# A change to a kernel

A Trainium2 kernel in Tile. Each change is traced through the code before it is run; then its result is given, and at the end why.

## The inputs

From the reference program:

~~~python
D_MODEL = 1024
BATCH = 1
SEQ = 1024
DEPTH = 2
CHUNK = 64
N_MIXERS = 2
N_RWKV = (DEPTH + 1) // 2
N_SSM = DEPTH // 2
RWKV_HEAD = 64
RWKV_HEADS = D_MODEL // RWKV_HEAD
DECAY_LORA = 64
AAA_LORA = 64
GATE_LORA = 160
GN_EPS = 64e-5
SSM_GROUP = 16
SSM_GROUPS = D_MODEL // SSM_GROUP
SSM_STATE = 64
D_FF = 4 * D_MODEL
DN_ALPHA = (2.0 * DEPTH) ** 0.25
DN_BETA = (8.0 * DEPTH) ** -0.25
LN_EPS = 1e-5
kernel_name = "rwkv7_s5_interleaved_deepnorm_trunk"
~~~

The reference program's inputs, by name, type and shape:

~~~text
x: float32 [1, 1024, 1024]
ln_g: float32 [4, 1024]
ln_b: float32 [4, 1024]
rw_mu: float32 [1, 6, 1024]
rw_w0: float32 [1, 1024]
rw_w1: float32 [1, 1024, 64]
rw_w2: float32 [1, 64, 1024]
rw_a0: float32 [1, 1024]
rw_a1: float32 [1, 1024, 64]
rw_a2: float32 [1, 64, 1024]
rw_g1: float32 [1, 1024, 160]
rw_g2: float32 [1, 160, 1024]
rw_k_k: float32 [1, 1024]
rw_k_a: float32 [1, 1024]
rw_r_k: float32 [1, 16, 64]
rw_wr: float32 [1, 1024, 1024]
rw_wk: float32 [1, 1024, 1024]
rw_wv: float32 [1, 1024, 1024]
rw_wo: float32 [1, 1024, 1024]
rw_lnx_g: float32 [1, 1024]
rw_lnx_b: float32 [1, 1024]
s5_a_re: float32 [1, 64, 64]
s5_a_im: float32 [1, 64, 64]
s5_log_dt: float32 [1, 64]
s5_b_re: float32 [1, 64, 64, 16]
s5_b_im: float32 [1, 64, 64, 16]
s5_c_re: float32 [1, 64, 16, 64]
s5_c_im: float32 [1, 64, 16, 64]
s5_d: float32 [1, 1024]
s5_w_glu: float32 [1, 1024, 2048]
mlp_w1: float32 [2, 1024, 4096]
mlp_w2: float32 [2, 4096, 1024]
~~~

## The kernel

This version passes the check below. Parts that the changes do not touch are left out, as marked.

~~~python
import math
from contextlib import ExitStack, contextmanager
import concourse.bass as bass
import concourse.tile as tile
from concourse import mybir
from concourse.masks import make_identity
F32 = mybir.dt.float32
F32R = mybir.dt.float32r
AF = mybir.ActivationFunctionType
ALU = mybir.AluOpType
AX = mybir.AxisListType
PSUM = bass.MemoryType.PSUM
DRAM = bass.MemoryType.DRAM
C = 1024
T = 1024
HT = 512
KT = 8
L = 64
KB2 = 2
INS1 = 12
INS2 = 13
VSH = (-1, 2, 2, 4, 64)
INS3 = 12
PACE = None
LN1R = -1
WO0R = 99000
S5R = 99500
LNG = (1, 3, 5)
LNT = (2, 5)
TB = 2
LN8R = 400000
MIXR = 100
W0B = 5
ARB = 5
GB = (2, 3, 4)
GV = True
AEN = (0, 0, 0, 0)
SEN = False
KBB = 2
KTB = 4
OB = 2
GTB = 1
LGB = 1
GWT = 'sq'
RK = (6000, 3000, 1000, 2500, 2000, 7000, 2600)
PB = 3
STB = 3
EB = (1, 1, 1, 1, (), 1)
GNG = (0, 0)
XM0 = False
G1L = True
WLG = (3, (), 0, 1)
STO = ()
STE = "scalar"
MIX0R = 1500
EVB = 4
LNU = (6,)
VM = ((0, 1, 3), (1, 3))
DECAY = math.exp(-0.5)
ALPHA = math.sqrt(2.0)
GN_EPS = 64e-5
LN_EPS = 1e-5
PV = ["mu0", "mu1", "mu2", "mu3", "mu4", "mu5", "w0", "a0", "k_k", "k_a", "r_k",
      "g0", "g1", "g2", "g3", "b0", "b1", "b2", "b3", "d"]
def trunk(ctx, tc, A):
    nc = tc.nc
    V, S, G, PE, SP = nc.vector, nc.scalar, nc.gpsimd, nc.tensor, nc.sync
    cp = ctx.enter_context(tc.tile_pool(name="cp", bufs=1))
    dr = ctx.enter_context(tc.tile_pool(name="dr", bufs=1, space=DRAM))
    wp = ctx.enter_context(tc.tile_pool(name="wp", bufs=3))
    ap = ctx.enter_context(tc.tile_pool(name="ap", bufs=1))
    tp = ctx.enter_context(tc.tile_pool(name="tp", bufs=2))
    pd = ctx.enter_context(tc.tile_pool(name="pd", bufs=3, space=PSUM))
    pl = ctx.enter_context(tc.tile_pool(name="pl", bufs=1, space=PSUM))
    pa = ctx.enter_context(tc.tile_pool(name="pa", bufs=2, space=PSUM))
    pc = ctx.enter_context(tc.tile_pool(name="pc", bufs=2, space=PSUM))
    @contextmanager
    def rank(base):
        keep = tc.cur_priority
        tc.cur_priority = base
        yield
        tc.cur_priority = keep
    kctx = ctx.enter_context(ExitStack())
    kp = kctx.enter_context(tc.tile_pool(name="kp", bufs=1))
    ident = cp.tile([128, 128], F32, name="ident")
    make_identity(nc, ident)
    pv = cp.tile([128, len(PV), KT], F32, name="pv")
    SP.dma_start(pv, A["pv"])
    pvh = kp.tile([128, 2, KT], F32, name="pvh")
    V.tensor_scalar(pvh, pv[:, 6:8], 0.5, None, op0=ALU.mult)
    kam = kp.tile([128, KT], F32, name="kam")
    V.tensor_scalar(kam, pv[:, PV.index("k_a")], -1.0, 1.0, op0=ALU.mult, op1=ALU.add)
    half = cp.tile([128, 1], F32, name="half")
    V.memset(half, 0.5)
    mum = kp.tile([128, 6, KT], F32, name="mum")
    V.tensor_scalar(mum, pv[:, 0:6], -1.0, 1.0, op0=ALU.mult, op1=ALU.add)
    def vec(n, k):
        i = PV.index(n)
        return pv[:, i, k : k + 1]
    ones_c = cp.tile([128, 128], F32, name="ones_c")
    V.memset(ones_c, 1.0 / C)
    hsel = kp.tile([128, 2], F32, name="hsel")
# ... lines 103 to 105 left out
    rksel = kp.tile([128, KT, 2], F32, name="rksel")
# ... lines 107 to 110 left out
    cmask = kp.tile([128, 8, L], F32, name="cmask")
    V.memset(cmask, 1.0)
    V.memset(cmask[:, :, 0:1], 0.0)
    sel = cp.tile([128, 2, 64], F32, name="sel")
    V.tensor_copy(sel, ident.rearrange("p (n e) -> p e n", e=2))
    mhalf = cp.tile([128, 64], F32, name="mhalf")
    V.memset(mhalf, -0.5)
    esum = kp.tile([128, 8], F32, name="esum")
    V.tensor_reduce(esum, ident.rearrange("p (b u) -> p b u", u=16), axis=AX.X, op=ALU.add)
    emask = kp.tile([128, 2], F32, name="emask")
    V.tensor_reduce(emask, esum.rearrange("p (b e) -> p e b", e=2), axis=AX.X, op=ALU.add)
    amask = kp.tile([128, 1, 2, L], F32, name="amask")
    V.memset(amask, 1.0)
    for p0 in (0, 64):
        for j, base in ((0, -1), (1, 0)):
# ... lines 126 to 129 left out
            )
    def split(src, hi, lo, e=None):
        S.copy(hi, src)
        (e or V).tensor_sub(lo, src, hi.bitcast(F32))
    def turn(out, x, idt, upper):
        if upper:
            PE.matmul(out, x, idt, start=True, stop=True)
        else:
            PE.transpose(out, x, idt)
    nw = [0]
    low = {}
    def wload(src, kt, n, key=None):
        step = 512 // n
        out = []
        for k0 in range(0, kt, step):
            kept = low.get((key, k0)) if key else None
            raw = wp.tile([128, step, n], F32, tag="wraw", name="wraw", bufs=2)
            SP.dma_start(raw, src[:, k0 : k0 + step])
            hi = wp.tile([128, step, n], F32R, tag="whi", name="whi")
            lo = wp.tile([128, step, n], F32R, tag="wlo", name="wlo")
            nw[0] += 1
            if kept is not None:
                SP.dma_start(lo.bitcast(F32).rearrange("p k n -> p (k n)"), kept)
                S.copy(hi, raw)
            else:
                split(raw, hi, lo, G if nw[0] % WLG[0] in WLG[1] and WLG[2] <= nw[0] < WLG[3] else V)
                if key:
                    low[key, k0] = dr.tile([128, 512], F32, name=f"low{len(low)}")
                    SP.dma_start(low[key, k0], lo.bitcast(F32).rearrange("p k n -> p (k n)"))
            out += [(hi[:, k], lo[:, k]) for k in range(step)]
        return out
    def inorder(prods):
        for x, y in zip(prods, prods[1:]):
            tc.add_manual_dep(y.ins, x.ins.name, mybir.DependencyInfo(
                mybir.DependencyClass.NoSync, mybir.DependencyReason.DATA), reason="order")
    bulk, hops = [], []
    ST = getattr(nc, STE)
    def mmb(p, w, x, **kw):
        bulk.append((PE.matmul(p, w, x, **kw).ins, x.shape[-1]))
    def mm3(p, whi, wlo, xh, xl, first, last):
        mmb(p, whi, xh, start=first, stop=False)
        mmb(p, whi, xl, start=False, stop=False)
        mmb(p, wlo, xh, start=False, stop=last)
    def pace(first, pauses, step):
        at, lim = 0, []
        for m, names in enumerate(hops):
            at += first if m == 0 else pauses[m - 1]
            for nm in names:
                lim.append((at, nm))
                at += step[m]
        done, j = 0, -1
        for ins, n in bulk:
            while j + 1 < len(lim) and lim[j + 1][0] <= done:
                j += 1
            if j >= 0 and done < at:
                tc.add_manual_dep(ins, lim[j][1], mybir.DependencyInfo(
                    mybir.DependencyClass.NoSync, mybir.DependencyReason.DATA), reason="pace")
            done += n
    def dense(p, w, xs):
        n = len(xs)
        for k in range(n):
            mm3(p, w[k][0], w[k][1], xs[k][0], xs[k][1], k == 0, k == n - 1)
    def optile(H, hl):
        if H == 1:
            return sp.tile([128, HT], F32R, tag="oB" + hl, name="oB" + hl, bufs=8)
        return ap.tile([128, HT], F32R, tag="oA" + hl, name="oA" + hl, bufs=8)
    def operand(src, H=0, e=None):
        h, l = optile(H, "h"), optile(H, "l")
        split(src, h, l, e)
        return h, l
    def psd():
        return pd.tile([128, HT], F32, tag="d", name="d")
    names = ["r", "k", "sg", "a", "g", "y"]
    scr = {n: dr.tile([C, T], F32, name="s_" + n) for n in names}
    scr["v"] = dr.tile([T, C], F32, name="s_v")
    carry_p = kp.tile([128, 3], F32, name="carry_p")
    pick = kp.tile([128, 2, 128], F32, name="pick")
# ... lines 207 to 209 left out
    def rwkv_proj(H):
        t0 = H * HT
        xs = []
        def wraw(nm, k0):
            w = wp.tile([128, 4, 128], F32, tag="wraw", name="wsc", bufs=2)
            SP.dma_start(w, A[nm][:, k0 : k0 + 4])
            return w
        first = []
        for k in range(KT):
            t = ap.tile([128, HT + 1], F32, tag="xs", name="xs", bufs=8)
            if H == 0:
                V.memset(t[:, 0:1], 0.0)
                SP.dma_start(t[:, 1:], A["xT"][k * 128 : (k + 1) * 128, 0:HT])
                if k == 0:
                    first = [wraw("wa1", k0) for k0 in (0, 4)]
            else:
                SP.dma_start(t, A["xT"][k * 128 : (k + 1) * 128, t0 - 1 : t0 + HT])
            xs.append(t)
        def spare(tag, n, bufs, pool=kp):
            t = pool.tile([128, n, HT], F32R, tag=tag, name="oS", bufs=bufs)
            return [t[:, k] for k in range(n)]
        def spare0():
            t = spare("vsa", 2, 2) + spare("vsa", 2, 2)
            for _ in range(4):
                t += spare("kbt", 1, KTB)
            t += [stash[:, k, l] for k in (1, 2, 3) for l in range(2)]
            t += spare("o", 1, OB) + spare("o", 1, OB)
            return [(t[2 * k], t[2 * k + 1]) for k in range(KT)]
        def mixes(j, dst=None):
            for k in range(KT):
                m = tp.tile([128, HT], F32, tag="m", name="m")
# ... lines 241 to 243 left out
                else:
                    m2 = tp.tile([128, HT], F32, tag="ev", name="m2", bufs=EVB)
# ... lines 246 to 264 left out
        def scaled(nm, parts):
            p = psd()
            n = 128 // len(parts)
            for k0 in range(0, KT, 4):
# ... lines 269 to 272 left out
                hi = wp.tile([128, 4, 128], F32R, tag="whi", name="whi")
                lo = wp.tile([128, 4, 128], F32R, tag="wlo", name="wlo")
# ... lines 275 to 278 left out
        def shifted(nm, ci, js):
            p1 = scaled(nm, [mum[:, j] for j in js])
            p2 = scaled(nm, [pv[:, j] for j in js])
            e = tp.tile([128, HT], F32, tag="ev", name="e2", bufs=EVB)
            S.copy(e, p2)
            hd = tp.tile([128, HT], F32, tag="ev", name="hd", bufs=EVB)
# ... lines 285 to 291 left out
        def half_sigmoid(t):
            S.activation(t, t, AF.Identity, bias=half, scale=0.5)
        hd = shifted("wa1", 0, (1, 4))
        S.activation(hd[0:64], hd[0:64], AF.Tanh)
        if H == 0:
            stash = ap.tile([128, 2 * KB2, 2, HT], F32R, tag="q", name="stash", bufs=1)
# ... lines 298 to 302 left out
        def gate_c():
            p = scaled("g1c", [mum[:, 5], pv[:, 5]])
            e = tp.tile([128, HT], F32, tag="ev", name="e2", bufs=EVB)
# ... lines 306 to 313 left out
            hd = tp.tile([128, HT], F32, tag="ev", name="hd", bufs=EVB)
# ... lines 315 to 319 left out
        def gate_a():
            hd = shifted("g1a", 1, (5,))
            S.activation(hd, hd, AF.Tanh, scale=0.5)
            half_sigmoid(hd)
            split(hd, *gx)
        for f in ((gate_a, gate_c) if G1L else (gate_c, gate_a)):
            f()
        def store_out(out, n, e):
            (ST if out in STO else SP).dma_start(scr[out][n * 128 : (n + 1) * 128, t0 : t0 + HT], e)
        w2, wg = [None], [None, None]
        def rates(n):
# ... lines 331 to 337 left out
            for j, out in ((0, "sg"), (1, "a")):
                e = tp.tile([128, HT], F32, tag="ev", name="ev", bufs=EVB)
# ... lines 340 to 342 left out
        def gate(n):
            if n % 4 == 0:
                wg[0] = wload(A["g2a"][:, n // 4], 4, 128, f"g2a{n}")
                rawb = wp.tile([128, 512], F32, tag="wraw", name="w2raw", bufs=2)
                SP.dma_start(rawb, A["g2b"][:, n * 128 : n * 128 + 512])
                wg[1] = wp.tile([128, 512], F32R, tag="whi", name="w2st")
# ... lines 349 to 354 left out
            e = tp.tile([128, HT], F32, tag="ev", name="ev", bufs=EVB)
            S.copy(e, p)
            store_out("g", n, e)
        def square(wn, out, xm, n):
            p = psd()
            w = [x for k0 in (0, 4) for x in wload(A[wn][n][:, k0 : k0 + 4], 4, 128, f"{wn}{n}-{k0}")]
            dense(p, w, xm)
            e = tp.tile([128, HT], F32, tag="ev", name="ev", bufs=EVB)
            S.copy(e, p)
            store_out(out, n, e)
        def squares(wn, out, xm, n):
            pp = [psd(), psd()]
            for k0 in (0, 4):
                ws = [wload(A[wn][n + j][:, k0 : k0 + 4], 4, 128, f"{wn}{n + j}-{k0}") for j in range(2)]
                for k in range(4):
                    for j in range(2):
                        mm3(pp[j], *ws[j][k], *xm[k0 + k], k0 + k == 0, k0 + k == KT - 1)
            for j in range(2):
                e = tp.tile([128, HT], F32, tag="ev", name="ev", bufs=EVB)
                S.copy(e, pp[j])
                store_out(out, n + j, e)
# ... lines 376 to 407 left out
        for cb in range(4):
# ... lines 409 to 421 left out
            for h in range(2):
                e = tp.tile([128, 2, 256], F32, tag="ev", name="evv", bufs=EVB)
# ... lines 424 to 430 left out
    NC, NP = 4, 4
# ... lines 432 to 436 left out
    def elem(m):
        D = Unit()
        D.m, D.H, D.q, D.t0 = m, m // 4, m % 2, (m // 2) * 256
        D.KB, D.AR, D.o, D.vsa = [], [], {}, {}
        D.bo = kp.tile([128, NC, NP], F32, tag="bo", name="bo", bufs=3)
        D.PL = kp.tile([128, NC, NP], F32, tag="PL", name="PL", bufs=3)
        for j in range(2):
            n0 = 4 * D.q + 2 * j
            ld = {}
            for nm in ("k", "sg", "a", "r"):
                t = kp.tile([128, 512], F32, tag="ld" + nm, name="ld" + nm, bufs=EB[3] if nm in EB[4] else 1)
# ... lines 448 to 451 left out
            def v3(t):
                return t.rearrange("p (c l) -> p c l", l=L)
            def per(i):
                return slice(256 * i, 256 * i + 256)
            def ci(t):
                return t[:, :, 2 * j : 2 * j + 2].rearrange("p c i -> p i c")
            sq = kp.tile([128, HT], F32, tag="sq", name="sq", bufs=EB[0])
            kk = kp.tile([128, HT], F32, tag="kk", name="kk", bufs=EB[1])
# ... lines 460 to 462 left out
            ps = pa.tile([128, HT], F32, tag="a", name="pss")
            for tt in range(4):
                PE.matmul(ps[:, tt * 2 : tt * 2 + 2], sq[:, tt * 128 : (tt + 1) * 128], hsel, start=True, stop=True)
            rn = kp.tile([128, 8], F32, tag="rn", name="rn", bufs=2)
# ... lines 467 to 470 left out
            pn = pa.tile([128, HT], F32, tag="a", name="pn")
# ... lines 472 to 475 left out
            E = kp.tile([128, 8, L + 1], F32, tag="E", name="E", bufs=EB[5])
# ... lines 477 to 480 left out
            kf = kp.tile([128, HT], F32, tag="kf", name="kf", bufs=EB[2])
# ... lines 482 to 485 left out
            ar = kp.tile([128, 8, 2, L], F32, tag="AR", name="AR", bufs=ARB)
            kb = kp.tile([128, 8, 2, L], F32, tag="KB", name="KB", bufs=KBB)
# ... lines 488 to 495 left out
            pb = pa.tile([128, HT], F32, tag="a", name="pb")
# ... lines 497 to 505 left out
    def amat(D):
        shp = [128, 2, NC, NP, 2, L]
        if D.m in (1, 3, 5):
            at = ap.tile(shp, F32, tag="q", name="AT2", bufs=1)
        else:
            at = kp.tile(shp, F32, tag="AT", name="AT", bufs=1)
        D.at = at
        for j in range(2):
            for c2 in range(2):
                pp = [pa.tile([128, 2, 2, 128], F32, tag="a", name="pA") for h in range(2)]
# ... lines 516 to 527 left out
    def kbtrans(D):
        D.kbt = {}
        for j in range(2):
            for c2 in range(2):
                p = pc.tile([128, 2, 2, 128], F32, tag="c", name="pT")
                for cc in range(2):
                    for i in range(2):
                        PE.transpose(p[:, cc, i], D.KB[j][:, 4 * i + 2 * c2 + cc].rearrange("p j l -> p (j l)"), ident)
                t = kp.tile([128, 2, 2, 128], F32, tag="kbt", name="kbt", bufs=KTB)
                S.copy(t, p)
                D.kbt[j, c2] = t
    def invert(D):
        at = D.at
        xa = kp.tile([128, 32, 32], F32, tag="xa", name="xa", bufs=1)
        x1 = kp.tile([128, 2, 16, 32], F32, tag="x1", name="x1", bufs=1)
        tmp = x1[:, 0].rearrange("p u j -> p (u j)")
        blk = x1[:, 1]
        xh = pl.tile([128, HT], F32, tag="l", name="xh")
        xv = xh.rearrange("p (t j) -> p t j", t=32)
        xt = kp.tile([128, 16, L], F32, tag="XT", name="XT", bufs=2)
# ... lines 548 to 568 left out
        pv1 = pl2 = pl.tile([128, HT], F32, tag="l", name="pv1").rearrange("p (u j) -> p u j", u=16)
# ... lines 570 to 591 left out
    def pct(name):
        return pc.tile([128, HT], F32, tag="c", name=name)[:, 0:256].rearrange("p (i v) -> p i v", i=NP)
    def chain(D, half):
        q, AR, at, xt = D.q, D.AR, D.at, D.xt
        if half == 0:
            hops.append([])
        vsa = kp.tile([128, 2, 2, NP, 64], F32, tag="vsa", name="vsa", bufs=2)
# ... lines 599 to 604 left out
        if st is None:
            st = kp.tile([128, NP, 64], F32, tag="st", name="st", bufs=STB)
            V.memset(st, 0.0)
        o = kp.tile([128, 2, NP, 64], F32, tag="o", name="o", bufs=OB)
        for cl in range(2):
            c = 2 * half + cl
            hop = []
            def arc(i, k):
                return AR[i // 2][:, 4 * (i % 2) + c, k]
# ... lines 614 to 618 left out
            R = o[:, cl]
# ... lines 620 to 629 left out
            stn = kp.tile([128, NP, 64], F32, tag="st", name="st", bufs=STB)
# ... lines 631 to 643 left out
    def gnorm(D, half):
        def gwt(shape, name):
            if D.m < 4:
                return tp.tile(shape, F32, tag="la", name=name, bufs=2)
            return kp.tile(shape, F32, tag=GWT, name=name, bufs=1)
# ... lines 649 to 652 left out
        sm = kp.tile([128, 8], F32, tag="sm", name="sm", bufs=2)
        V.tensor_reduce(sm, og, axis=AX.X, op=ALU.add)
# ... lines 655 to 658 left out
        vr = kp.tile([128, 8], F32, tag="sm", name="vr", bufs=2)
        V.tensor_reduce(vr, sq, axis=AX.X, op=ALU.add)
# ... lines 661 to 664 left out
        if half == 0:
            D.lg = kp.tile([128, 2, 256], F32, tag="lg", name="lg", bufs=LGB)
# ... lines 667 to 681 left out
        gt = kp.tile([128, NP, 128], F32, tag="gt", name="gt", bufs=GTB)
        SP.dma_start(gt, scr["g"][rows, t0 : t0 + 128].rearrange("(i p) t -> p i t", p=128))
        p = pc.tile([128, HT], F32, tag="c", name="py").rearrange("p (u h c l) -> p u h c l", u=2, h=2, c=2)
# ... lines 685 to 688 left out
        SP.dma_start(scr["y"][rows, t0 : t0 + 128].rearrange("(i p) t -> p i t", p=128), gt)
    def run(gen):
        for _ in gen:
            pass
# ... lines 693 to 704 left out
        last = None
# ... lines 706 to 744 left out
    def htile(H):
        if H == 0:
            return ap.tile([128, HT + 1], F32, tag="xs", name="hA", bufs=8)[:, 0:HT]
        return sp.tile([128, HT], F32, tag="hB", name="hB", bufs=8)
    def layer_norm(h, gi, H, split_out=True):
        g, b = f"g{gi}", f"b{gi}"
        def lt(name, tag="la"):
            return tp.tile([128, HT], F32, tag=tag, name=name, bufs=2)
        def plt(name):
            return pl.tile([128, HT], F32, tag="l", name=name)
        a, b2 = lt("sa"), lt("sb")
        G.tensor_add(a, h[0], h[1])
        G.tensor_add(a, a, h[2])
        V.tensor_add(b2, h[3], h[4])
        for t in h[5:7]:
            V.tensor_add(b2, b2, t)
        V.tensor_add(b2, b2, h[7])
        V.tensor_add(a, a, b2)
        pm = plt("pm")
        PE.matmul(pm, ones_c, a, start=True, stop=True)
        for t in h:
            V.tensor_sub(t, t, pm)
        sa = [lt("sq0"), lt("sq1")]
        for k, t in enumerate(h):
            if k < 2:
                S.activation(sa[k], t, AF.Square)
            else:
                q = lt("sq", "m")
                S.activation(q, t, AF.Square)
                (G if k % 2 else V).tensor_add(sa[k % 2], sa[k % 2], q)
        V.tensor_add(sa[0], sa[0], sa[1])
        pq = plt("pq")
        for t in range(4):
            PE.matmul(pq[:, t : t + 1], sa[0][:, t * 128 : (t + 1) * 128], ones_c[:, 0:1], start=True, stop=True)
        rs = tp.tile([128, 4], F32, tag="rs", name="rs")
        V.tensor_scalar(rs, pq[:, 0:4], LN_EPS, None, op0=ALU.add)
        G.tensor_tensor(rs, rs, mhalf[:, 0:4], op=ALU.pow)
        rb = lt("rb").rearrange("p (t n) -> p t n", t=4)
        S.copy(rb, rs.unsqueeze(2).broadcast_to([128, 4, 128]))
        pr = plt("pr")
        for t in range(4):
            PE.transpose(pr[:, t * 128 : (t + 1) * 128], rb[:, t], ident)
        ops = []
        for k, t in enumerate(h):
            V.tensor_mul(t, t, pr)
            S.activation(t, t, AF.Identity, bias=vec(b, k), scale=vec(g, k))
            if split_out:
                ops.append(operand(t, H, G if k in LNG else V))
        return ops
    def last_norm(h, gi, c):
        g, b = f"g{gi}", f"b{gi}"
        HW = HT // 2
        cs = slice(HW * c, HW * c + HW)
        hc = [t[:, cs] for t in h]
        ab = tp.tile([128, 2, HW], F32, tag="la", name="sab", bufs=2)
        a, b2 = ab[:, 0], ab[:, 1]
        G.tensor_add(a, hc[0], hc[1])
        G.tensor_add(a, a, hc[2])
        V.tensor_add(b2, hc[3], hc[4])
        V.tensor_add(b2, b2, hc[5])
        pm = pl.tile([128, HT], F32, tag="l", name="pm")[:, 0:HW]
        parts = [a, b2, hc[6], hc[7]]
        for k, x in enumerate(parts):
            PE.matmul(pm, ones_c, x, start=k == 0, stop=k == 3)
        sab = tp.tile([128, 2, HW], F32, tag="la", name="sq01", bufs=2)
        for k, t in enumerate(hc):
            V.tensor_sub(t, t, pm)
            if k < 2:
                S.activation(sab[:, k], t, AF.Square)
            else:
                q = tp.tile([128, HT], F32, tag="m", name="sq")[:, 0:HW]
                S.activation(q, t, AF.Square)
                (G if k in LNT else V).tensor_add(sab[:, int(k in LNT)], sab[:, int(k in LNT)], q)
        pq = pl.tile([128, HT], F32, tag="l", name="pq")
        for t in range(2):
            for j in range(2):
                PE.matmul(pq[:, t : t + 1], sab[:, j, t * 128 : (t + 1) * 128], ones_c[:, 0:1], start=j == 0, stop=j == 1)
        rs = tp.tile([128, 4], F32, tag="rs", name="rs")[:, 0:2]
        V.tensor_scalar(rs, pq[:, 0:2], LN_EPS, None, op0=ALU.add)
        G.tensor_tensor(rs, rs, mhalf[:, 0:2], op=ALU.pow)
        rb = tp.tile([128, 4, 128], F32, tag="la", name="rb", bufs=2)
        S.copy(rb[:, 0:2], rs.unsqueeze(2).broadcast_to([128, 2, 128]))
        pr = pl.tile([128, HT], F32, tag="l", name="pr")
        for j in range(2):
            PE.transpose(pr[:, j * 128 : (j + 1) * 128], rb[:, j], ident)
        for k, t in enumerate(hc):
            V.tensor_mul(t, t, pr[:, 0:HW])
            if k in LNU:
                G.tensor_scalar(t, t, vec(g, k), vec(b, k), op0=ALU.mult, op1=ALU.add)
            else:
                S.activation(t, t, AF.Identity, bias=vec(b, k), scale=vec(g, k))
            SP.dma_start(A["out"][k * 128 : (k + 1) * 128, HT + HW * c : HT + HW * c + HW], t)
    def yload(H):
        ys = []
        for k in range(KT):
            y = tp.tile([128, HT], F32, tag="m", name="yl")
            SP.dma_start(y, scr["y"][k * 128 : (k + 1) * 128, H * HT : (H + 1) * HT])
            ys.append(operand(y, H))
        return ys
    def wo(H):
        t0 = H * HT
        ys = yload(H)
        hs = []
        for n in range(KT):
            p = psd()
            dense(p, wload(A["wo"][n], KT, 128), ys)
            h = htile(H)
            SP.dma_start(h, A["xT"][n * 128 : (n + 1) * 128, t0 : t0 + HT])
            V.scalar_tensor_tensor(h, h, ALPHA, p, op0=ALU.mult, op1=ALU.add)
            hs.append(h)
        return hs
    def mlp(i, H, h, xo):
        nb = 32 // KB2
        nw = 512 // KB2
        qs = {}
        def up(b):
            qs[b] = []
            for n in range(KB2):
                p = psd()
                dense(p, wload(A["mw1"][i, b * KB2 + n], KT, 128), xo)
                r = tp.tile([128, HT], F32, tag="ev", name="rl", bufs=EVB)
                S.activation(r, p, AF.Relu)
                G.tensor_mul(r, r, r)
                qt = qbuf[:, n + KB2 * (b % 2)]
                split(r, qt[:, 0], qt[:, 1])
                qs[b].append((qt[:, 0], qt[:, 1]))
        def down(b, cs=slice(0, HT)):
            for n2 in range(C // nw):
                w = wload(A["mw2"][i, b, n2], KB2, nw)
                for n in range(nw // 128):
                    p = psd()[:, cs]
                    dense(p, [(x[:, n * 128 : (n + 1) * 128], y[:, n * 128 : (n + 1) * 128]) for x, y in w],
                          [(x[:, cs], y[:, cs]) for x, y in qs[b]])
                    z = h[n2 * (nw // 128) + n][:, cs]
                    if b == 0:
                        V.scalar_tensor_tensor(z, z, ALPHA, p, op0=ALU.mult, op1=ALU.add)
                    else:
                        V.tensor_add(z, z, p)
        up(0)
        last = TB if i == 1 and H == 1 else 0
        for b in range(nb - last):
            if b + 1 < nb:
                up(b + 1)
            down(b)
            yield
        if last:
            for b in range(nb - last + 1, nb):
                up(b)
            for c in range(2):
                for b in range(nb - last, nb):
                    down(b, slice(256 * c, 256 * c + 256))
                yield
    def glu(H, h):
        ys = yload(H)
        for n in range(KT):
            p1, p2 = psd(), psd()
            dense(p2, wload(A["glu"][KT + n], KT, 128), ys)
            s = tp.tile([128, HT], F32, tag="ev", name="sgl", bufs=EVB)
            S.activation(s, p2, AF.Tanh, scale=0.5)
            G.tensor_scalar(s, s, 0.5, 0.5, op0=ALU.mult, op1=ALU.add)
            dense(p1, wload(A["glu"][n], KT, 128), ys)
            V.tensor_mul(s, s, p1)
            V.scalar_tensor_tensor(h[n], h[n], ALPHA, s, op0=ALU.mult, op1=ALU.add)
    SL = 8
    NSC = HT // SL
    tT = dr.tile([KT, 128, 2, 4, 128], F32, name="tT")
    tB = dr.tile([KT, 128, 4, 2, 128], F32, name="tB")
    tC = dr.tile([KT, 128, 4, 2, 128], F32, name="tC")
    def s5_tables():
        n = [0]
        def t32():
            n[0] += 1
            return pp.tile([128, 32], F32, name=f"q{n[0]}")
        pw = pp.tile([128, 2, 32, 9], F32, name="pw")
        dt, lr, li, mg, th, sn, cs, tq, tr = (t32() for _ in range(9))
        SP.dma_start(dt, A["s5ldt"])
        SP.dma_start(lr, A["s5are"])
# ... lines 922 to 927 left out
        MG = 12582912.0
        V.tensor_scalar(tq, th, 1.0 / (2 * math.pi), MG, op0=ALU.mult, op1=ALU.add)
        V.tensor_scalar(tq, tq, -MG, None, op0=ALU.add)
        c1 = 6.28125
        c2 = 0.0019350051879882812
        c3 = 2 * math.pi - c1 - c2
        for cc in (c1, c2, c3):
            V.scalar_tensor_tensor(th, tq, -cc, th, op0=ALU.mult, op1=ALU.add)
        V.tensor_scalar(th, th, 0.5, None, op0=ALU.mult)
        V.tensor_scalar(th, th, math.pi / 2, -math.pi / 2, op0=ALU.min, op1=ALU.max)
        S.activation(sn, th, AF.Sin)
        V.tensor_scalar(cs, th, -1.0, math.pi / 2, op0=ALU.mult, op1=ALU.add)
        V.tensor_scalar(cs, cs, math.pi, None, op0=ALU.min)
        S.activation(cs, cs, AF.Sin)
        V.tensor_mul(tq, sn, cs)
        V.tensor_mul(tr, sn, sn)
        V.tensor_scalar(tq, tq, 2.0, None, op0=ALU.mult)
        V.tensor_scalar(tr, tr, -2.0, 1.0, op0=ALU.mult, op1=ALU.add)
        V.memset(pw[:, 0, :, 0], 1.0)
        V.memset(pw[:, 1, :, 0], 0.0)
        V.tensor_mul(pw[:, 0, :, 1], mg, tr)
        V.tensor_mul(pw[:, 1, :, 1], mg, tq)
        for j in (1, 2, 4):
            sp_ = [128, 2, 32, j]
            w1, w2 = (pp.tile([128, 2, 32, 4], F32, tag=nm, name=nm, bufs=1)[:, :, :, 0:j] for nm in ("wx", "wy"))
# ... lines 953 to 957 left out
        for l in range(4):
# ... lines 959 to 962 left out
            else:
# ... lines 964 to 967 left out
                V.tensor_mul(im, re1, im1)
                V.tensor_scalar(im, im, 2.0, None, op0=ALU.mult)
            V.tensor_copy(aw[:, l, :, 1], re)
            V.tensor_scalar(bw[:, l, :, 0], im, -1.0, None, op0=ALU.mult)
        den, nr, cr, ci = mg, dt, cs, tr
        V.tensor_mul(den, lr, lr)
        V.tensor_mul(tq, li, li)
        V.tensor_add(den, den, tq)
        V.reciprocal(den, den)
        V.tensor_scalar(nr, pw[:, 0, :, 1], -1.0, None, op0=ALU.add)
        ni = pw[:, 1, :, 1]
        V.tensor_mul(cr, nr, lr)
# ... lines 980 to 986 left out
        kpads = [pp.tile([128, 4, 16, 16], F32, name=f"kpad{j}") for j in range(2)]
        for kpad in kpads:
            G.memset(kpad[:, :, 0:8], 0.0)
        bc = pp.tile([128, 2, 2, 32, 16], F32, name="bc")
# ... lines 991 to 993 left out
        bb, b2, c2 = (pp.tile([128, 2, 32, 16], F32, name=nm) for nm in ("bb", "b2", "c2"))
# ... lines 995 to 1004 left out
        c1 = bc[:, 1]
        S.mul(c1[:, 1], c1[:, 1], -1.0)
        for f in range(KT):
            gs = slice(4 * f, 4 * f + 4)
            kpad = kpads[f % 2]
            ca = pp.tile([128, 4, 2, 9, 16], F32, tag="ca", name="ca", bufs=1)
            bp = pp.tile([128, 4, 2, 8, 16], F32, tag="bp", name="bp", bufs=1)
            def expand(dst, x, y, npow):
                S.copy(dst[:, :, :, 0], x[:, :, gs].rearrange("p r g c -> p g r c"))
                w = pp.tile([128, 4, 2, 8, 16], F32, tag="tw", name="tw", bufs=1)[:, :, :, 0 : npow - 1]
                sh4 = [128, 4, npow - 1, 16]
                pr_, pi_ = (pw[:, k, gs, 1:npow].unsqueeze(3).broadcast_to(sh4) for k in range(2))
                for ri in range(2):
                    V.tensor_mul(dst[:, :, ri, 1:], pr_, x[:, ri, gs].unsqueeze(2).broadcast_to(sh4))
                    V.tensor_mul(w[:, :, ri], pi_, y[:, ri, gs].unsqueeze(2).broadcast_to(sh4))
                V.tensor_add(dst[:, :, :, 1:], dst[:, :, :, 1:], w)
# ... lines 1021 to 1023 left out
            p = pa.tile([128, 4, 128], F32, tag="a", name="pk")
# ... lines 1025 to 1038 left out
            bs = pp.tile([128, 4, 2, 128], F32, tag="bs", name="bs", bufs=1)
            for hf in range(2):
                p = pa.tile([128, 2, 2, 128], F32, tag="a", name="pb2")
# ... lines 1042 to 1047 left out
    def s5(H, h):
        hb = s5p.tile([128, 32, 2, NSC + 1], F32, tag="hb", name="hb", bufs=1)
# ... lines 1050 to 1054 left out
        for f2 in range(4):
            u1 = s5p.tile([128, 2, 8, 4, 16], F32, tag="u1", name="u1", bufs=2)
            for j in range(2):
                p = pa.tile([128, 4, 128], F32, tag="a", name="pu1")
                src = h[2 * f2 + j].rearrange("p (m s) -> p s m", s=4)
                for s in range(4):
                    PE.transpose(p[:, s], src[:, 3 - s], ident)
                S.copy(u1[:, j].rearrange("p g s c -> p s g c"), p.rearrange("p s (g c) -> p s g c", g=8))
            for j in range(2):
                f = 2 * f2 + j
                p = pc.tile([128, HT], F32, tag="c", name="pu2").rearrange("p (g n) -> p g n", g=8)
                for g in range(8):
                    for e in range(2):
                        PE.matmul(p[64 * (1 - e) : 64 * (1 - e) + 64, g], u1[:, j, g].rearrange("p s c -> p (s c)"),
                                  sel[:, e], start=True, stop=True)
                u = s5p.tile([128, 8, NSC], F32, tag="ug", name="ug", bufs=8)
                S.copy(u, p)
                ug.append(u)
                tb = s5p.tile([128, 4, 2, 128], F32, tag="tab", name="tb", bufs=4)
                SP.dma_start(tb, tB[f])
                p = pa.tile([128, 4, 2, NSC], F32, tag="a", name="pbu")
                for g2 in range(4):
                    for ri in range(2):
                        for par in range(2):
                            qs = slice(64 * par, 64 * par + 64)
                            PE.matmul(p[qs, g2, ri], tb[:, g2, ri, qs], u[:, 2 * g2 + par], start=True, stop=True)
                S.copy(hb[:, 4 * f : 4 * f + 4, :, 1:], p)
        def advance(dst, src, l):
            n = len(range(*dst.indices(NSC + 1)))
            for e, g0, g1 in ((V, 0, 16), (G, 16, 32)) if n > 16 else ((V, 0, 32),):
                shp = [128, g1 - g0, 2, n]
                t1, t2 = (s5p.tile([128, 1024], F32, tag="u1", name=nm, bufs=2)[:, 0 : (g1 - g0) * 2 * n].rearrange(
                    "p (g r n) -> p g r n", g=g1 - g0, r=2) for nm in ("t1", "t2"))
                x = hb[:, g0:g1, :, src]
                e.tensor_mul(t1, x, aw[:, l, g0:g1].unsqueeze(3).broadcast_to(shp))
                for ri in range(2):
                    e.tensor_mul(t2[:, :, ri], x[:, :, 1 - ri],
                                 bw[:, l, g0:g1, ri : ri + 1].broadcast_to([128, g1 - g0, n]))
                e.tensor_add(t1, t1, t2)
                y = hb[:, g0:g1, :, dst]
                e.tensor_add(y, y, t1)
        for l in range(3):
            d = 1 << l
            advance(slice(2 * d, NSC + 1, 2 * d), slice(d, NSC, 2 * d), l)
        for c in range(8, NSC + 1, 8):
            advance(slice(c, c + 1), slice(c - 8, c - 7), 3)
        for l in (2, 1, 0):
            d = 1 << l
            advance(slice(d, NSC, 2 * d), slice(0, NSC - d, 2 * d), l)
        if H == 0:
            carry[0] = sp.tile([128, 32, 2], F32, tag="cy", name="cy", bufs=1)
            V.tensor_copy(carry[0], hb[:, :, :, NSC])
        for f2 in range(4):
            y1 = s5p.tile([128, SL, 4, 2, 16], F32, tag="u1", name="y1", bufs=2)
            tabs = []
            for f in (2 * f2, 2 * f2 + 1):
                tt = s5p.tile([128, 2, 512], F32, tag="tab", name="tt", bufs=4)
                SP.dma_start(tt, tT[f].rearrange("p two g n -> p two (g n)"))
                tcm = s5p.tile([128, 4, 2, 128], F32, tag="tab", name="tcm", bufs=4)
                SP.dma_start(tcm, tC[f])
                tabs.append((f, tt.rearrange("p two (g n) -> p two g n", g=4), tcm))
            pp = [r.tile([128, HT], F32, tag=t, name="py").rearrange("p (g n) -> p g n", g=4)
                  for r, t in ((pc, "c"), (pa, "a"))]
            for g2 in range(4):
                for par in range(2):
                    for j, (f, tv, tcm) in enumerate(tabs):
                        PE.matmul(pp[par][64 * j : 64 * j + 64, g2], ug[f][:, 2 * g2 + par], tv[:, par, g2],
                                  start=g2 == 0, stop=False, skip_group_check=True)
            prods = []
            for g2 in range(4):
                for ri in range(2):
                    for j, (f, tv, tcm) in enumerate(tabs):
                        for par in range(2):
                            qs = slice(64 * par, 64 * par + 64)
                            prods.append(PE.matmul(pp[par][64 * j : 64 * j + 64, g2], hb[qs, 4 * f + g2, ri, 0:NSC],
                                                   tcm[qs, g2, ri], start=False, stop=ri == 1, skip_group_check=True))
            inorder(prods)
            for par in range(2):
                S.copy(y1[:, :, :, par].rearrange("p t g c -> p g t c"), pp[par].rearrange("p g (t c) -> p g t c", t=SL))
            for j in range(2):
                f = 2 * f2 + j
                js = slice(64 * j, 64 * j + 64)
                p = pl.tile([128, HT], F32, tag="l", name="pyt").rearrange("p (t n) -> p t n", t=SL)
                for t in range(SL):
                    PE.transpose(p[:, t], y1[js, t].rearrange("p g r c -> p (g r c)"), ident[js, js])
                y = s5p.tile([128, HT], F32, tag="yg", name="yg", bufs=1)
                V.scalar_tensor_tensor(y.rearrange("p (c t) -> p t c", t=SL), h[f].rearrange("p (c t) -> p t c", t=SL),
                                       vec("d", f), p, op0=ALU.mult, op1=ALU.add)
                S.activation(y, y, AF.Gelu_apprx_tanh)
                SP.dma_start(scr["y"][f * 128 : (f + 1) * 128, H * HT : (H + 1) * HT], y)
    def store(H, h):
        for k in range(KT):
            SP.dma_start(A["out"][k * 128 : (k + 1) * 128, H * HT : (H + 1) * HT], h[k])
    core()
    kctx.close()
    sp = ctx.enter_context(tc.tile_pool(name="sp", bufs=1))
    aw = sp.tile([128, 4, 32, 2], F32, name="aw")
    bw = sp.tile([128, 4, 32, 2], F32, name="bw")
    qbuf = ap.tile([128, 2 * KB2, 2, HT], F32R, tag="q", name="qbuf", bufs=1)
    tc.cur_priority = 200000
    hA, xo = first_out
    ma = mlp(0, 0, hA, xo)
    for _ in range(INS1):
        next(ma)
    hB = wo(1)
    with rank(99000):
        xoB = layer_norm(hB, 0, 1)
    run(ma)
    with tc.tile_pool(name="pp", bufs=1) as pp:
        with rank(S5R):
            s5_tables()
    s5p = ctx.enter_context(tc.tile_pool(name="s5p", bufs=1))
    with rank(99000):
        layer_norm(hA, 1, 0, False)
    with rank(99300):
        s5(0, hA)
    mb = mlp(0, 1, hB, xoB)
    for _ in range(INS3):
        next(mb)
    glu(0, hA)
    with rank(99000):
        xo = layer_norm(hA, 2, 0)
    run(mb)
    with rank(99000):
        layer_norm(hB, 1, 1, False)
    with rank(99400):
        s5(1, hB)
    ma = mlp(1, 0, hA, xo)
    for _ in range(INS2):
        next(ma)
    glu(1, hB)
    with rank(99000):
        xoB = layer_norm(hB, 2, 1)
    run(ma)
    with rank(99000):
        layer_norm(hA, 3, 0, False)
    store(0, hA)
    mb = mlp(1, 1, hB, xoB)
    for _ in range(32 // KB2 - TB + 1):
        next(mb)
    with rank(LN8R):
        last_norm(hB, 3, 0)
    run(mb)
    with rank(99000):
        last_norm(hB, 3, 1)
    if PACE:
        pace(*PACE)
def layout(inp):
# ... lines 1203 to 1209 left out
    lnx = np.stack([g["rw_lnx_g"][0], g["rw_lnx_b"][0]])
    def blocks(w, n, kt=KT):
        return w.reshape(kt, 128, w.shape[1] // n, n).transpose(2, 1, 0, 3)
    for nm in ("wr", "wk"):
        out[nm] = blocks(g["rw_" + nm][0], 128)
    def gperm(w):
        return w.reshape(-1, 2, 2, 2, 2, 64)[:, :, :, :, ::-1].transpose(0, 1, 2, 4, 3, 5).reshape(-1, C)
    out["wo"] = blocks(gperm(g["rw_wo"][0].T).T, 128)
    def hperm(w):
        return w.reshape(-1, 2, 4, 2, 64).transpose(0, 1, 3, 2, 4).reshape(-1, C)
    out["lnx"] = hperm(lnx)
    out["wv"] = blocks(hperm(g["rw_wv"][0]), 256)
    out["wa1"] = blocks(np.concatenate([g["rw_w1"][0], g["rw_a1"][0]], 1), 128)[0]
    w = g["rw_g1"][0]
    out["g1a"] = blocks(w[:, :128], 128)[0]
    out["g1c"] = blocks(np.concatenate([w[:, 128:]] * 4, 1), 128)[0]
    out["wa2"] = np.concatenate([g["rw_w2"][0], g["rw_a2"][0]], 0).reshape(128, 2, 4, 128)
    w = gperm(g["rw_g2"][0])
    out["g2a"] = w[:128].reshape(128, 2, 4, 128)
    out["g2b"] = np.concatenate([w[128:]] * 4, 0)
    out["mw1"] = np.stack([blocks(w, 128) for w in g["mlp_w1"]])
    nw = 512 // KB2
    out["mw2"] = g["mlp_w2"].reshape(2, 32 // KB2, KB2, 128, C // nw, nw).transpose(0, 1, 4, 3, 2, 5)
    out["glu"] = blocks(g["s5_w_glu"][0], 128)
    def states(a):
        return a.reshape((32, 2, 64) + a.shape[2:]).transpose((1, 2, 0) + tuple(range(3, a.ndim + 1))).reshape((128, 32) + a.shape[2:])
# ... lines 1236 to 1242 left out
def kernel(**inputs):
# ... lines 1244 to 1246 left out
    arrays = {f"in_{n}_dram": a for n, a in layout(inputs).items()}
    nc = bacc.Bacc("TRN2", target_bir_lowering=False, num_devices=1)
    aps = {n[3:-5]: nc.dram_tensor(n, a.shape, mybir.dt.from_np(a.dtype), kind="ExternalInput").ap()
           for n, a in arrays.items()}
    aps["out"] = nc.dram_tensor("out_0_dram", (C, T), F32, kind="ExternalOutput").ap()
    with tile.TileContext(nc, schedule_with_timeline_sim=True) as tc, ExitStack() as ctx:
        trunk(ctx, tc, aps)
    r = run_bass_kernel_spmd(nc, [arrays], core_ids=[0])
    return np.ascontiguousarray(r.results[0]["out_0_dram"].T)[None]
~~~

## The check

Each version is built for the chip and then run in the instruction-level simulator with its race detector on. The run must end, and the outputs must be finite and agree with the reference within bounds. A version can fail by a data race, a semaphore race, a deadlock, NaN or inf, wrong values, a read of memory that it has not written, or a refusal by the build. The simulator fills memory that was never written with NaN and refuses most reads of bytes that still belong to an earlier tile. Tile gives a tile its slot at its first write; tiles of one tag take their slots in the order in which the code first writes them, while other ready work may be reordered; a deadlock over slots is found when the kernel is built. The race detector takes semaphore waits and drains, with what follows from them, as order. Queue order serves between TensorE's matmuls and transposes, except in the row-tile case below; on another engine it does not order a compute instruction's write after an earlier compute instruction's read, whatever the distance. It also counts as data races, when nothing orders them, two engines on one PSUM bank and 32-partition quadrant, reads included; two matmuls from different row tiles of one tiling mode into one bank and quadrant; and two Pool instructions in which different Q7 cores both read or both write the same 16 partitions, the cores being counted from each operand's start partition. A wait on an engine's compute instruction covers its earlier compute instructions. Most reads of SBUF or PSUM bytes last written under another tensor's name are refused, padding included.

## Change 1, to the kernel above

~~~diff
--- before.py
+++ after.py
@@ -28,6 +28,7 @@
 LNG = (1, 3, 5)
 LNT = (2, 5)
 TB = 2
+JB = 3
 LN8R = 400000
 MIXR = 100
 W0B = 5
@@ -137,6 +138,7 @@
         else:
             PE.transpose(out, x, idt)
     nw = [0]
+    behind = []
     low = {}
     def wload(src, kt, n, key=None):
         step = 512 // n
@@ -144,7 +146,7 @@
         for k0 in range(0, kt, step):
             kept = low.get((key, k0)) if key else None
             raw = wp.tile([128, step, n], F32, tag="wraw", name="wraw", bufs=2)
-            SP.dma_start(raw, src[:, k0 : k0 + step])
+            behind.append(SP.dma_start(raw, src[:, k0 : k0 + step]))
             hi = wp.tile([128, step, n], F32R, tag="whi", name="whi")
             lo = wp.tile([128, step, n], F32R, tag="wlo", name="wlo")
             nw[0] += 1
@@ -853,8 +855,7 @@
             V.scalar_tensor_tensor(h, h, ALPHA, p, op0=ALU.mult, op1=ALU.add)
             hs.append(h)
         return hs
-    def mlp(i, H, h, xo):
-        nb = 32 // KB2
+    def blocks(i, h, xo, qbuf):
         nw = 512 // KB2
         qs = {}
         def up(b):
@@ -868,7 +869,7 @@
                 qt = qbuf[:, n + KB2 * (b % 2)]
                 split(r, qt[:, 0], qt[:, 1])
                 qs[b].append((qt[:, 0], qt[:, 1]))
-        def down(b, cs=slice(0, HT)):
+        def down(b, first=False, cs=slice(0, HT)):
             for n2 in range(C // nw):
                 w = wload(A["mw2"][i, b, n2], KB2, nw)
                 for n in range(nw // 128):
@@ -876,24 +877,98 @@
                     dense(p, [(x[:, n * 128 : (n + 1) * 128], y[:, n * 128 : (n + 1) * 128]) for x, y in w],
                           [(x[:, cs], y[:, cs]) for x, y in qs[b]])
                     z = h[n2 * (nw // 128) + n][:, cs]
-                    if b == 0:
+                    if first:
                         V.scalar_tensor_tensor(z, z, ALPHA, p, op0=ALU.mult, op1=ALU.add)
                     else:
                         V.tensor_add(z, z, p)
+        return up, down
+    def mlp(i, h, xo, qbuf):
+        nb = 32 // KB2
+        up, down = blocks(i, h, xo, qbuf)
         up(0)
-        last = TB if i == 1 and H == 1 else 0
-        for b in range(nb - last):
+        for b in range(nb):
             if b + 1 < nb:
                 up(b + 1)
-            down(b)
+            down(b, b == 0)
             yield
-        if last:
-            for b in range(nb - last + 1, nb):
-                up(b)
-            for c in range(2):
-                for b in range(nb - last, nb):
-                    down(b, slice(256 * c, 256 * c + 256))
-                yield
+    def both(i, hP, hQ, P, Q, tops, first, after):
+        nw = 512 // KB2
+        P1, P2, Q2 = P[0:4], P[4:8], Q[4:8]
+        T1, T2, T3, T4 = tops
+        qs = {}
+        def raw(pool, tag, f, k0):
+            t = pool.tile([128, 4, 128], F32, tag=tag, name="raw", bufs=2)
+            d = SP.dma_start(t, A["mw1"][i, f][:, k0 : k0 + 4])
+            if pool is tp or f < 2 * first + 2:
+                tc.add_manual_dep(d.ins, (after if pool is tp else behind[-1]).ins.name, mybir.DependencyInfo(
+                    mybir.DependencyClass.Sync, mybir.DependencyReason.DATA), reason="order")
+            return t
+        def weights(t):
+            hi = wp.tile([128, 4, 128], F32R, tag="whi", name="whi")
+            lo = wp.tile([128, 4, 128], F32R, tag="wlo", name="wlo")
+            split(t, hi, lo)
+            return hi, lo
+        def product(p, t, xs, add=False):
+            hi, lo = weights(t)
+            for k in range(4):
+                for j, (w, x) in enumerate(((hi, xs[k][0]), (hi, xs[k][1]), (lo, xs[k][0]))):
+                    PE.matmul(p, w[:, k], x, start=not add and k + j == 0, stop=k == 3 and j == 2, skip_group_check=True)
+        def ev(name):
+            return tp.tile([128, HT], F32, tag="ev", name=name, bufs=EVB)
+        def power(dst, x):
+            S.activation(dst, x, AF.Relu)
+            G.tensor_mul(dst, dst, dst)
+            qh, ql = (jp.tile([128, HT], F32R, tag=nm, name=nm, bufs=6) for nm in ("qh", "ql"))
+            split(dst, qh, ql)
+            return qh, ql
+        def up(b):
+            f1, f2 = 2 * b, 2 * b + 1
+            r11, r12 = raw(wp, "wraw", f1, 0), raw(wp, "wraw", f1, 4)
+            r21, r22 = raw(tp, "m", f2, 0), raw(tp, "m", f2, 4)
+            s1, s2 = (tp.tile([128, 4, 128], F32, tag="la", name=nm, bufs=2) for nm in ("s1", "s2"))
+            G.tensor_add(s1, r21, r22)
+            G.tensor_sub(s2, s1, r11)
+            pa_ = psd()
+            product(pa_, r11, P1)
+            m1 = ev("m1")
+            S.copy(m1, pa_)
+            pb_ = psd()
+            product(pb_, s2, T2)
+            V.tensor_add(m1, pb_, m1)
+            product(pa_, r12, P2, True)
+            r = ev("rl")
+            c1 = power(r, pa_)
+            G.tensor_sub(r21, r11, r21)
+            pc_ = psd()
+            product(pc_, r21, T3)
+            u3 = ev("u3")
+            V.tensor_add(u3, pc_, m1)
+            pd_ = psd()
+            product(pd_, s1, T1)
+            m5 = ev("m5")
+            S.copy(m5, pd_)
+            G.tensor_sub(s2, r12, s2)
+            pe_ = psd()
+            product(pe_, r22, T4)
+            G.tensor_add(m5, m5, u3)
+            V.tensor_sub(u3, u3, pe_)
+            product(pd_, s2, Q2, True)
+            V.tensor_add(m1, pd_, m1)
+            c2, c4, c3 = power(u3, u3), power(m5, m5), power(m1, m1)
+            qs[b] = (c1, c2), (c3, c4)
+        def down(b):
+            for n2 in range(C // nw):
+                w = wload(A["mw2"][i, b, n2], KB2, nw)
+                for n in range(nw // 128):
+                    for h, q, fresh in ((hP, qs[b][0], b == first), (hQ, qs[b][1], False)):
+                        p = psd()
+                        dense(p, [(x[:, n * 128 : (n + 1) * 128], y[:, n * 128 : (n + 1) * 128]) for x, y in w], q)
+                        z = h[n2 * (nw // 128) + n]
+                        if fresh:
+                            V.scalar_tensor_tensor(z, z, ALPHA, p, op0=ALU.mult, op1=ALU.add)
+                        else:
+                            V.tensor_add(z, z, p)
+        return up, down
     def glu(H, h):
         ys = yload(H)
         for n in range(KT):
@@ -1150,10 +1225,13 @@
     sp = ctx.enter_context(tc.tile_pool(name="sp", bufs=1))
     aw = sp.tile([128, 4, 32, 2], F32, name="aw")
     bw = sp.tile([128, 4, 32, 2], F32, name="bw")
-    qbuf = ap.tile([128, 2 * KB2, 2, HT], F32R, tag="q", name="qbuf", bufs=1)
+    def qtile():
+        return ap.tile([128, 2 * KB2, 2, HT], F32R, tag="q", name="qbuf", bufs=1)
+    NB = 32 // KB2
     tc.cur_priority = 200000
+    qbuf = qtile()
     hA, xo = first_out
-    ma = mlp(0, 0, hA, xo)
+    ma = mlp(0, hA, xo, qbuf)
     for _ in range(INS1):
         next(ma)
     hB = wo(1)
@@ -1163,38 +1241,80 @@
     with tc.tile_pool(name="pp", bufs=1) as pp:
         with rank(S5R):
             s5_tables()
-    s5p = ctx.enter_context(tc.tile_pool(name="s5p", bufs=1))
+    sctx = ctx.enter_context(ExitStack())
+    s5p = sctx.enter_context(tc.tile_pool(name="s5p", bufs=1))
     with rank(99000):
         layer_norm(hA, 1, 0, False)
     with rank(99300):
         s5(0, hA)
-    mb = mlp(0, 1, hB, xoB)
-    for _ in range(INS3):
-        next(mb)
-    glu(0, hA)
-    with rank(99000):
-        xo = layer_norm(hA, 2, 0)
-    run(mb)
+    run(mlp(0, hB, xoB, qbuf))
     with rank(99000):
         layer_norm(hB, 1, 1, False)
     with rank(99400):
         s5(1, hB)
-    ma = mlp(1, 0, hA, xo)
-    for _ in range(INS2):
-        next(ma)
+    sctx.close()
+    jp = ctx.enter_context(tc.tile_pool(name="jp", bufs=1))
+    glu(0, hA)
+    with rank(99000):
+        xo = layer_norm(hA, 2, 0)
+    t3 = []
+    for k in range(4):
+        t = jp.tile([128, HT], F32, tag="qh", name="t3", bufs=6)
+        G.tensor_sub(t, hA[k + 4], hA[k])
+        t3.append(t)
     glu(1, hB)
     with rank(99000):
         xoB = layer_norm(hB, 2, 1)
-    run(ma)
+    ua, da = blocks(1, hA, xo, qbuf)
+    ua(0)
+    for b in range(JB - 1):
+        ua(b + 1)
+        da(b, b == 0)
+    tops = [[], [], [], []]
+    t3b = qtile()
+    with rank(99100):
+        for k in range(4):
+            a = tp.tile([128, HT], F32, tag="m", name="ta")
+            V.tensor_sub(a, xo[k][0].bitcast(F32), hB[k])
+            V.tensor_add(a, a, xo[k][1].bitcast(F32))
+            d = [jp.tile([128, HT], F32R, tag="t1", name="t1", bufs=8) for _ in range(2)]
+            split(a, *d)
+            tops[0].append(d)
+            a = tp.tile([128, HT], F32, tag="m", name="tb")
+            G.tensor_add(a, t3[k], hB[k])
+            d = [jp.tile([128, HT], F32R, tag="t2", name="t2", bufs=8) for _ in range(2)]
+            split(a, *d)
+            tops[1].append(d)
+            after = G.tensor_sub(a, a, hB[k + 4])
+            tops[3].append(operand(a))
+        for k in range(4):
+            d = t3b[:, k, 0], t3b[:, k, 1]
+            split(t3[k], *d)
+            tops[2].append(d)
+    uj, dj = both(1, hB, hA, xoB, xo, tops, JB, after)
+    da(JB - 1, JB == 1)
+    uj(JB)
+    for b in range(JB + 1, NB):
+        uj(b)
+        dj(b - 1)
+    qbuf = qtile()
+    ub, db = blocks(1, hB, xoB, qbuf)
+    ub(0)
+    dj(NB - 1)
     with rank(99000):
         layer_norm(hA, 3, 0, False)
     store(0, hA)
-    mb = mlp(1, 1, hB, xoB)
-    for _ in range(32 // KB2 - TB + 1):
-        next(mb)
-    with rank(LN8R):
-        last_norm(hB, 3, 0)
-    run(mb)
+    for b in range(JB - TB):
+        ub(b + 1)
+        db(b)
+    for b in range(JB - TB + 1, JB):
+        ub(b)
+    for c in range(2):
+        for b in range(JB - TB, JB):
+            db(b, False, slice(256 * c, 256 * c + 256))
+        if c == 0:
+            with rank(LN8R):
+                last_norm(hB, 3, 0)
     with rank(99000):
         last_norm(hB, 3, 1)
     if PACE:
~~~

### Trace

1. Diff in order.
   - `JB = 3` and a list `behind` are added. `wload` keeps each raw load's instruction in `behind`.
   - `mlp` is split into `blocks` (up/down with `qbuf` passed in) and a plain generator. `down` gains `first`.
   - `both` is new: seven half-K products per pair of feature blocks. It uses tags `wraw`, `m`, `la`, `whi`/`wlo`, `ev`, PSUM `d`, and `qh`/`ql` (6 slots each).
   - `qtile()` allocates tag `q` (1 slot), three times in all.
   - `s5p` gets its own stack and is closed before pool `jp`. `glu(0, hA)` moves after `s5(1)`, where `glu(1, hB)` already stood.
   - `t3`, `tops` and `t3b` are formed. The tail covers blocks 3..15 jointly and blocks 0..2 of hB at the end.

2. Is the algebra right? Let A11, A12 be block f1's K halves, A21, A22 be f2's, P = hB's operand, Q = hA's. `tops[0]` = xo[k] − hB[k] = Q1−P1. `t3` = Q2−Q1, which is `tops[2]`. `tops[1]` = t3+P1. `tops[3]` = that − P2.
   - In `up`: s1=A21+A22, s2=s1−A11, later r21:=A11−A21 and s2:=A12−s2.
   - m1 = A11P1 + s2·T2. pa_ then adds A12P2, giving f1·P.
   - u3 = m1 + (A11−A21)T3. m5 = s1T1 + u3 = f2·Q. u3 − A22T4 = f2·P.
   - pd_ = s1T1 + (A12−S2)Q2, plus m1 = f1·Q.
   
   Expanding f1·Q: A11P1 + (A21+A22−A11)(Q2−Q1+P1) + (A21+A22)(Q1−P1) + (A12+A11−A21−A22)Q2 = A11Q1 + A12Q2. This is correct. `qs[b] = (c1, c2), (c3, c4)` pairs P with (f1,f2) and Q with (f1,f2), matching `down`.

3. Are sources still intact when read? hA is scaled by `da(0)`, but `t3` reads hA earlier in the code, and T1 rebuilds Q1 as hi+lo from `xo`. hB is first changed in `dj(3)`, after `tops` in the code. Those dependencies run through named tiles, so Tile orders them.

4. Does every block land once, with ALPHA once? hA: da(0) with `first` True, da(1), da(2) (`JB == 1` False), dj(3..15). hB: dj(3) has `b == first`, so ALPHA applies there; dj(4..15) add. The tail runs ub(0) before dj(15), then ub(1), db(0), ub(2), and per half db(1), db(2), all adding. Sixteen blocks each. qbuf halves are b%2: ub(2) rewrites half 0 after db(0) in the code, while db(1) reads half 1. `last_norm(hB,3,0)` follows db(2) on columns 0..255.

5. PSUM groups: `product(pa_, r12, P2, True)` runs with start=False after a stop=True and a ScalarE read. The Trainium skill's PSUM page says that stopping has no effect on the written bits and that engine accesses do not change them, so the second product adds. A `d` tile fills its own bank, so no other `first_mm` clears it. Likewise pd_. The ScalarE read and the later matmul write touch one tile, so Tile places a wait between them. Three slots: pa_ is released by `power`'s Relu, pb_ by the add; pd_ and pe_ then take freed banks. Each vector instruction takes one PSUM input.

6. Could tag `qh` deadlock? Six slots. t3 takes 4. uj(3): c1 and c2 take the two free; c4 and c3 need two t3 slots, released after T2's add and the splits into `t3b`. uj(4): four slots come from t3's remaining two plus c1/c2... Counting live ones: uj(3) holds 4, so c1 and c2 of block 4 take 2, and c4, c3 wait for dj(3), which stands later in the code. Does dj(3) need anything held by the waiters? It needs `d`, `wraw`, `whi`, `wlo`. All five PSUM tiles of uj(4) end in reads by `S.copy`, `power(r, pa_)`, V adds or V sub into `ev` tiles, none behind a `qh` write after c1. r11 and r12 are released by splits and Pool subtractions. So dj(3) can be issued first and frees 4.
   
   Middle trip, uj(5) before dj(4): c4/c3(4) took 2 of the freed 4, so 2 are free for c1, c2, as before. Last: uj(15), then dj(14), ub(0), dj(15); nothing else takes `qh`.

7. Tag `ev`, 4 slots: m1, rl, u3, m5. m1(5) takes rl(4)'s slot, rl(5) takes u3(4)'s. u3(5) needs m5(4) or m1(4), which wait on dj(3), earlier in the code than uj(5). No cycle. ub(0)'s `rl` tiles wait at worst on dj(14), also earlier.

8. Tag `q`, 1 slot: `t3b`'s first write needs the old qbuf released, and qbuf's last reader is da(2), later in the code. Does da(2) need t3b? It needs qbuf, `wraw` and `d` tiles, all preceding uj(3)'s. It is ready independently, so it runs, then t3b is written. The third `qtile()` is first written in ub(0), after uj(15), t3b's last reader. Shape 4×2×512 holds k=0..3.

9. Tag `oA`, 8 slots, all held by xo. `operand(a)` allocates four more. xo[0..3] are last read by ua(2) and T1, both earlier; `both` keeps only `Q[4:8]`. T1 for k precedes T4 for k. Four slots free, four taken. xoB stays in `oB`, and no later `oB` tile is made.

10. Tags `m` and `la`: ta/tb use `m`; r21, r22 fill both slots. tb's last reader is T4's split, which needs xo released as in step 9. `after` is the last tb subtraction and depends on no later load. s1 and s2 fill `la`; s2's rewrite follows reads by S and V, tracked as usual. `layer_norm(hA,3)` takes both tags later.

11. Manual edges: raw `tp` loads wait for `after`; f1=6 waits for `behind[-1]`, da(2)'s last load. Both producers are earlier and need nothing of the loads that wait for them, so the edges close no cycle, and added waits cannot remove an order.

12. Space: s5p held hb 16640 + u1 8192 + ug 16384 + tab 16384 + yg 2048 = 59648 bytes. jp: qh 12288 + ql 12288 + t1 16384 + t2 16384 = 57344, less than the pool it replaces. `sctx.close()` closes the topmost pool, and jp then opens over it. ug, hb and y have no reader after s5(1); y reaches glu through DRAM, written before both reads, in separate halves.

13. Pool and names: every new Pool operand is SBUF at partition 0 with all 128 partitions, so no cross-core mismatch. In `G.tensor_sub(r21, r11, r21)`, the earlier read of r21 made s1, on which the s2 subtraction already waits. All matmul operands are float32r from `split`. Every r/s/T tile is written whole before its first read.

14. Left-out lines of the rwkv phase touch none of the new names except through `wload`, whose change is only a recorded handle.

15. Weighing: no fault was found. The riskiest new access is the write of `qh`/`t3b` slots whose release stands later in the code; it closes because `da(JB - 1, JB == 1)` and `dj(b - 1)` need no tile of the waiting writers. Values agree by the expansion in step 2. The forecast is a pass, with slot scheduling as the residual doubt.

Verdict before the run: it passes the check (chance of passing: 85 in 100).

### Result

The version passed the check. It also gave the right result on a Trainium2 chip.

## Why change 1 passed

A near version deadlocked:

~~~text
DeadlockException: Deadlock detected!
Tile qbuf_19888 (needed by I-19961, InstTensorCopy from kernel.py::133) is waiting for a slot of tag 'q' of pool 'ap' (bufs=1); all of that tag's slots are held by qbuf_9515.
Tile wraw_20179 (needed by I-20180, InstDMACopy from kernel.py::148) is waiting for a slot of tag 'wraw' (without tag= or offset=, a tile's tag is its name) of pool 'wp' (bufs=2); all of that tag's slots are held by wraw_20135, wraw_20157.
[cut]
~~~

From that version to this one:

~~~diff
--- before.py
+++ after.py
@@ -139,4 +139,5 @@
             PE.transpose(out, x, idt)
     nw = [0]
+    behind = []
     low = {}
     def wload(src, kt, n, key=None):
@@ -146,5 +147,5 @@
             kept = low.get((key, k0)) if key else None
             raw = wp.tile([128, step, n], F32, tag="wraw", name="wraw", bufs=2)
-            SP.dma_start(raw, src[:, k0 : k0 + step])
+            behind.append(SP.dma_start(raw, src[:, k0 : k0 + step]))
             hi = wp.tile([128, step, n], F32R, tag="whi", name="whi")
             lo = wp.tile([128, step, n], F32R, tag="wlo", name="wlo")
@@ -899,6 +900,6 @@
             t = pool.tile([128, 4, 128], F32, tag=tag, name="raw", bufs=2)
             d = SP.dma_start(t, A["mw1"][i, f][:, k0 : k0 + 4])
-            if pool is tp:
-                tc.add_manual_dep(d.ins, after.ins.name, mybir.DependencyInfo(
+            if pool is tp or f < 2 * first + 2:
+                tc.add_manual_dep(d.ins, (after if pool is tp else behind[-1]).ins.name, mybir.DependencyInfo(
                     mybir.DependencyClass.Sync, mybir.DependencyReason.DATA), reason="order")
             return t
@@ -1292,6 +1293,6 @@
             tops[2].append(d)
     uj, dj = both(1, hB, hA, xoB, xo, tops, JB, after)
+    da(JB - 1, JB == 1)
     uj(JB)
-    da(JB - 1, JB == 1)
     for b in range(JB + 1, NB):
         uj(b)
~~~

The tight place is the one-slot tag `q`. `t3b = qtile()` is first written by `split(t3[k], *d)`, which needs the old `qbuf` released. The last readers of that `qbuf` are the matmuls of `da(2)`. `uj(3)` then reads `t3b` in `product(pc_, r21, T3)`.

The passing code writes `da(JB - 1, JB == 1)` before `uj(JB)`. Tiles of one tag are first written in code order, so the `wraw`, `whi`, `wlo` and `d` tiles of `da(2)` come ahead of those of `uj(3)`. It drains, `qbuf` goes, and `t3b` can be written.

The near version called `uj(JB)` first. Its message names the new `q` tile, `qbuf_19888`, waiting at a `TensorCopy` for `qbuf_9515`. It also names `wraw_20179`, waiting while two `wraw` tiles are held. `uj(3)` needed `t3b`, `t3b` needed `da(2)` done, and `da(2)` stood behind `uj(3)` for shared slots. Which shared tag closes the ring is cut from the message; the three-slot `whi`/`wlo` are likely.

The edge from `behind[-1]` also holds the f1 = 6 loads behind the last load of `da(2)`. Neither change was run alone. The deciding rule is Tile's slot order applied to the code, with the message confirming the `q` wait.

The trace in hindsight. The forecast was right. Step 8 decided it: it asked whether `da(2)` needs `t3b` and placed its tiles before those of `uj(3)`. It names `wraw` and `d` there; `whi` and `wlo` follow the same order. Recounted: block sums in step 2 cancel to the four products; 59648 and 57344 bytes; sixteen blocks for each half; six `qh` slots with four held by `t3`. Step 14 rests on left-out lines. The pass settles the slot doubts on `q`, `qh`, `ev`, `m` and `wraw` as built; the stated chip run gave the right result, so values hold there too.

To carry over. When a single-slot buffer is reused for a new operand, check that the old buffer's last readers, with all their pool tiles, stand in the code before the first user of the new operand that shares those tags.
